# A change to a kernel

A Trainium2 kernel in Tile. Each change is traced through the code before it is run; then its result is given, and at the end why.

## The inputs

From the reference program:

~~~python
D_MODEL = 2048
BATCH = 1
SEQ = 256
DEPTH = 1
A_HEADS = 8
A_HEAD_DIM = 128
A_WIDTH = A_HEADS * A_HEAD_DIM
MOBA_BLOCK = 256
MOBA_TOPK = 3
MOBA_QBLOCK = 64
R_HEADS = 4
R_QK_DIM = 256
R_V_DIM = 512
R_QK_WIDTH = R_HEADS * R_QK_DIM
R_V_WIDTH = R_HEADS * R_V_DIM
R_CHUNK = 256
_FF_RAW = -(-8 * D_MODEL // 3)
D_FF = -(-_FF_RAW // 256) * 256
EPS = 1e-6
SEQ_ALIGN = 256
kernel_name = "moba_retention_gated_hybrid"
_drawn_inputs = setup_inputs
def setup_inputs(seed: int = 0) -> dict:
    key = jax.random.key(seed)
    ks = jax.random.split(key, 12)
    _, in_cols = _split_points()
    f32 = jnp.float32
    def w(k, shape, fan_in):
        return jax.random.normal(k, shape, f32) * (fan_in ** -0.5)
    def gain(k, shape):
        return 1.0 + 0.02 * jax.random.normal(k, shape, f32)
    return {
        "x": jax.random.normal(ks[0], (BATCH, SEQ, D_MODEL), f32),
        "w_in": w(ks[1], (DEPTH, D_MODEL, in_cols), D_MODEL),
        "w_o_attn": w(ks[2], (DEPTH, A_WIDTH, D_MODEL), A_WIDTH),
        "w_o_ret": w(ks[3], (DEPTH, R_V_WIDTH, D_MODEL), R_V_WIDTH),
        "w_out": w(ks[4], (DEPTH, D_MODEL, D_MODEL), D_MODEL),
        "q_norm": gain(ks[5], (DEPTH, A_HEAD_DIM)),
        "k_norm": gain(ks[6], (DEPTH, A_HEAD_DIM)),
        "norm_mix": gain(ks[7], (DEPTH, D_MODEL)),
        "norm_ffn": gain(ks[8], (DEPTH, D_MODEL)),
        "w_ffn_in": w(ks[9], (DEPTH, D_MODEL, 2 * D_FF), D_MODEL),
        "w_ffn_out": w(ks[10], (DEPTH, D_FF, D_MODEL), D_FF),
    }
def setup_inputs(seed=0):
    import zlib
    import numpy as np
    out = dict(_drawn_inputs(seed))
    spreads = {}
    factors = {'q_norm': 8.0, 'k_norm': 8.0, 'norm_mix': 3.675, 'norm_ffn': 4.09}
    for name, (base, spread) in spreads.items():
        noise = np.random.default_rng([zlib.crc32(name.encode()), seed]).standard_normal(out[name].shape)
        drawn = base * np.exp(spread * noise) if base else spread * noise
        out[name] = __import__('jax').numpy.asarray(drawn.astype(out[name].dtype))
    for name, factor in factors.items():
        out[name] = (out[name] * factor).astype(out[name].dtype)
    return out
~~~

## The kernel

This version passes the check below.

~~~python
import math
from contextlib import ExitStack
import concourse.bass as bass
import concourse.tile as tile
from concourse import mybir
from concourse._compat import with_exitstack
from concourse.masks import make_identity
F32 = mybir.dt.float32
F32R = mybir.dt.float32r
AF = mybir.ActivationFunctionType
ALU = mybir.AluOpType
AX = mybir.AxisListType
PSUM = bass.MemoryType.PSUM
P = 128
S = 256
NB = S // P
D = 2048
NK = D // P
NC = 512
AH, AD = 8, 128
RH, RD, RV = 4, 256, 512
FF = 5632
NJ = FF // NC
NF = FF // P
EPS = 1e-6
FAR = 1e30
LOAD_KT = 4
PARTS = (3, 3, 3, 2)
PLAIN = (0, 2, 4, 6, 9)
FIRST = 4
WARM = 9
SPLIT_KT = 2
LOAD_AHEAD = 8
SPLIT_AHEAD = 3
MOVE = 9
@with_exitstack
def hybrid_layer_kernel(ctx, tc, xt, x, w_in, w_oa, w_or, w_out, qg, kg, gm, gf, w_fi, w_fo, out):
    nc = tc.nc
    const = ctx.enter_context(tc.tile_pool(name="const", bufs=1))
    big = ctx.enter_context(tc.tile_pool(name="big", bufs=1))
    wp = ctx.enter_context(tc.tile_pool(name="wp", bufs=1))
    ep = ctx.enter_context(tc.tile_pool(name="ep", bufs=1))
    sp = ctx.enter_context(tc.tile_pool(name="sp", bufs=1))
    dr = ctx.enter_context(tc.tile_pool(name="dr", bufs=1, space=bass.MemoryType.DRAM))
    att_scope = ExitStack()
    at = att_scope.enter_context(tc.tile_pool(name="at", bufs=1))
    ps = ctx.enter_context(tc.tile_pool(name="ps", bufs=1, space=PSUM))
    count = [0]
    def nm(s):
        count[0] += 1
        return f"{s}_{count[0]}"
    def unit(dt=F32R, shape=(P, 2048)):
        return big.tile(list(shape), dt, tag="u", bufs=14, name=nm("u"))
    def pair():
        return ep.tile([P, NB, NC], F32, tag="e", bufs=5, name=nm("e"))
    def small(w):
        return sp.tile([P, w], F32, tag="s", bufs=24, name=nm("s"))
    def bank():
        return ps.tile([P, NC], F32, tag="sd", bufs=4, name=nm("sd"))
    def split(hi, lo, src, scale=None):
        if scale is None:
            nc.scalar.activation(hi, src, AF.Copy)
            nc.vector.tensor_tensor(lo, src, hi, op=ALU.subtract)
        else:
            nc.scalar.activation(hi, src, AF.Copy, scale=scale)
            nc.vector.scalar_tensor_tensor(lo, src, scale, hi, op0=ALU.mult, op1=ALU.subtract)
    def mm3(o, lhs, rhs, start=True, stop=True):
        (lh, ll), (rh, rl) = lhs, rhs
        nc.tensor.matmul(o, lh, rh, start=start, stop=False)
        nc.tensor.matmul(o, lh, rl, start=False, stop=False)
        nc.tensor.matmul(o, ll, rh, start=False, stop=stop)
    def rsqrt(a, w):
        r = small(w)
        t = small(w)
        nc.scalar.activation(r, a, AF.Sqrt)
        nc.vector.reciprocal(r, r)
        nc.vector.tensor_tensor(t, r, r, op=ALU.mult)
        nc.vector.tensor_tensor(t, t, a, op=ALU.mult)
        nc.vector.tensor_scalar(t, t, -0.5, 1.5, op0=ALU.mult, op1=ALU.add)
        nc.vector.tensor_tensor(r, r, t, op=ALU.mult)
        return r
    groups = []
    raws = {}
    extra = []
    def raw_tile(key, small_=False):
        if small_:
            raws[key] = extra[0].tile([P, SPLIT_KT, NC], F32, tag="raw2", bufs=4, name=nm("raw"))
        else:
            raws[key] = wp.tile([P, LOAD_KT, NC], F32, tag="raw", bufs=3, name=nm("raw"))
        return raws[key]
    newest = {}
    def traced():
        return nc.cur_bb.bb.instructions[-1]
    def split_weights(hi, lo, src):
        nc.scalar.activation(hi, src, AF.Copy)
        newest["hi"] = traced()
        nc.vector.tensor_tensor(lo, src, hi, op=ALU.subtract)
        newest["lo"] = traced()
    def in_turn(fn, *a):
        with tc.issue_after(newest["hi"]), tc.issue_after(newest["lo"]):
            fn(*a)
    def wparts():
        return [wp.tile([P, SPLIT_KT, NC], F32R, tag=x, bufs=SPLIT_AHEAD + 1, name=nm("w" + x)) for x in ("hi", "lo")]
    def load_tiles(t, k0, step, w, kts, a, ln):
        n = len(kts)
        d = kts[1] - kts[0] if n > 1 else 1
        src = w[kts[0] * P:(kts[-1] + 1) * P, a:a + ln].rearrange("(k p) n -> p k n", p=P)[:, ::d, :]
        nc.sync.dma_start(t[:, k0:k0 + (n - 1) * step + 1:step, :], src)
    def plain(w, cols, kts, lhs, evac, before=None, load_kt=LOAD_KT, end=0.0):
        ci = nm("c")
        st = {}
        begin = not groups
        out_groups = []
        def load(i):
            if (ci, i) in raws:
                return
            t = raw_tile((ci, i), load_kt == SPLIT_KT)
            step = 1 if begin and i < FIRST else SPLIT_KT if begin else load_kt
            n_all = len(kts[i:i + load_kt])
            for k in range(0, n_all, step):
                kk = kts[i + k:i + min(k + step, n_all)]
                c0 = 0
                for a, ln in cols:
                    load_tiles(t[:, :, c0:c0 + ln], k, 1, w, kk, a, ln)
                    c0 += ln
                if begin:
                    load_xt(kk[0], len(kk))
        def split_(j, n):
            if begin:
                for k in range(n):
                    split_xt(j + k)
            hi, lo = st[j] = wparts()
            o = j % load_kt
            split_weights(hi[:, 0:n, :], lo[:, 0:n, :], raws[ci, j - o][:, o:o + n, :])
        def mm(j, n):
            if j == 0:
                if before:
                    before()
                st["acc"] = [ps.tile([P, NC], F32, tag="pm", bufs=4, name=nm("pm")) for _ in range(NB)]
            hi, lo = st.pop(j)
            for b in range(NB):
                bs = slice(b * P, (b + 1) * P)
                for i in range(n):
                    lh, ll = lhs(kts[j + i])
                    mm3(st["acc"][b], (lh[:, bs], ll[:, bs]), (hi[:, i, :], lo[:, i, :]),
                        start=j + i == 0, stop=j + i == len(kts) - 1)
            if j + n == len(kts):
                evac(st.pop("acc"))
        j = 0
        while j < len(kts):
            n = 1 if begin and j < FIRST else SPLIT_KT
            out_groups.append((lambda i=j - j % load_kt: load(i), lambda j=j, n=n: split_(j, n), lambda j=j, n=n: mm(j, n), 2, 2.72,
                               1.22 + (end if j + n == len(kts) else 0)))
            j += n
        return out_groups
    def strassen(w, ca, cb, evac):
        ci = nm("c")
        st = {}
        k1 = lambda kk: kk // 2 * 4 + kk % 2
        out_groups = []
        def sd():
            return ps.tile([P, NC], F32, tag="sd", bufs=4, name=nm("sd"))
        def pm():
            return ps.tile([P, NC], F32, tag="pm", bufs=4, name=nm("pm"))
        def first_load(i, n):
            if (ci, i, n) not in raws:
                k = k1(4 * i + 2 * n)
                load_tiles(raw_tile((ci, i, n), True), 0, 1, w, [k, k + 1], ca, NC)
        def first_split(i, n):
            hi, lo = st["f", i, n] = wparts()
            split_weights(hi, lo, raws[ci, i, n])
        def first_mm(i, n):
            if i == 0 and n == 0:
                st["P"] = pm()
            hi, lo = st.pop(("f", i, n))
            for k in range(2):
                kk = 4 * i + 2 * n + k
                mm3(st["P"], lhs_s("A11", kk), (hi[:, k, :], lo[:, k, :]), start=kk == 0, stop=kk == NK // 2 - 1)
            if i == 1 and n == 1:
                st["c"] = pair()
                nc.scalar.activation(st["c"][:, 0, :], st.pop("P"), AF.Copy)
        def load(kk):
            if (ci, "m", kk) in raws:
                return
            t = raw_tile((ci, "m", kk))
            k = k1(kk)
            load_tiles(t, 0, 3, w, [k, k + 2], ca, NC)
            load_tiles(t, 1, 1, w, [k, k + 2], cb, NC)
        def split_(kk, g):
            t = raws[ci, "m", kk]
            hi, lo = st[kk, g] = wparts()
            if g == 0:
                nc.vector.tensor_tensor(t[:, 0:2, :], t[:, 0:3:2, :], t[:, 1:2, :].to_broadcast([P, 2, NC]), op=ALU.add)
                split_weights(hi, lo, t[:, 2:4, :])
                nc.vector.tensor_tensor(t[:, 2, :], t[:, 0, :], t[:, 2, :], op=ALU.add)
                nc.vector.tensor_tensor(t[:, 3, :], t[:, 2, :], t[:, 3, :], op=ALU.add)
            elif g == 1:
                split_weights(hi, lo, t[:, 0:2, :])
            else:
                split_weights(hi, lo, t[:, 2:4, :])
        def mm(kk, g):
            if kk == 0 and g == 0:
                for x in "YTWZ":
                    st[x] = sd()
                for x in "XV":
                    st[x] = pm()
            hi, lo = st.pop((kk, g))
            todo = ((("S4", "T"), ("A12", "Y")), (("S1", "W"), ("S3", "V")), (("S2", "X"), ("A22", "Z")))[g]
            for i, (a, x) in enumerate(todo):
                mm3(st[x], lhs_s(a, kk), (hi[:, i, :], lo[:, i, :]), start=kk == 0, stop=kk == NK // 2 - 1)
            if kk == NK // 2 - 1 and g == 2:
                evac(st)
        for i in range(2):
            for n in range(2):
                out_groups.append((lambda i=i, n=n: first_load(i, n), lambda i=i, n=n: first_split(i, n), lambda i=i, n=n: first_mm(i, n), 1, 1.36, 1.22))
        for kk in range(NK // 2):
            for g in range(3):
                out_groups.append((lambda kk=kk: load(kk), lambda kk=kk, g=g: split_(kk, g), lambda kk=kk, g=g: mm(kk, g), 1, 1.36,
                                   3.82 if g == 0 else 8.2 if kk == NK // 2 - 1 and g == 2 else 1.22))
        return out_groups
    def mixed(a, b, lead, tail):
        r = b[:lead]
        b, end = b[lead:len(b) - tail], b[len(b) - tail:]
        share = sum(g[5] for g in a + b) / sum(g[4] for g in a + b)
        late = 0.0
        a, b = list(a), list(b)
        while a or b:
            g = (b if b and (late > 0 or not a) else a).pop(0)
            late += g[5] - share * g[4]
            r.append(g)
        return r + end
    jobs = []
    now = [0]
    def later(d, fn, *a):
        count[0] += 1
        jobs.append((now[0] + 2 * d, count[0], fn, a))
    def run_jobs(upto):
        while True:
            due = [j for j in jobs if j[0] <= upto]
            if not due:
                return
            j = min(due, key=lambda j: j[:2])
            jobs.remove(j)
            j[2](*j[3])
    g_mix = const.tile([P, NK], F32, name="g_mix")
    g_ffn = const.tile([P, NK], F32, name="g_ffn")
    nc.gpsimd.dma_start(g_mix, gm)
    zero = const.tile([P, NC], mybir.dt.bfloat16, name="zero")
    nc.vector.memset(zero, 0.0)
    warm = small(4)
    nc.scalar.activation(warm, zero[:, 0:4], AF.Copy)
    wb = bank()
    for _ in range(WARM):
        nc.tensor.matmul(wb, zero[:, 0:P], zero, start=True, stop=True)
    xtv = xt.rearrange("p (k s) -> p k s", s=S)
    hT = [(unit(shape=(P, 8, S)), unit(shape=(P, 8, S))) for _ in range(2)]
    xraw = {}
    def load_xt(kt, n):
        if kt % 4 == 0:
            xraw[kt // 4] = pair().rearrange("p b (k s) -> p (b k) s", s=S)
        nc.sync.dma_start(xraw[kt // 4][:, kt % 4:kt % 4 + n, :], xtv[:, kt:kt + n, :])
    def split_xt(kt):
        h, l = hT[kt // 8]
        split(h[:, kt % 8, :], l[:, kt % 8, :], xraw[kt // 4][:, kt % 4, :], scale=g_mix[:, kt:kt + 1])
    def lhs_h(kt):
        h, l = hT[kt // 8]
        return h[:, kt % 8, :], l[:, kt % 8, :]
    ident = at.tile([P, P], F32, name="ident")
    rel = at.tile([P, 3 * P], F32, name="rel")
    dec = at.tile([P, RH, S], F32, name="dec")
    gqk = const.tile([P, 2], F32, name="gqk")
    rstd = const.tile([P, NB], F32, name="rstd")
    rstd_q = const.tile([P, NB], F32, name="rstd_q")
    rstd_n = const.tile([P, NB], F32, name="rstd_n")
    rstd_c = const.tile([P, NB], F32, name="rstd_c")
    rstd2 = const.tile([P, NB], F32, name="rstd2")
    ss = const.tile([P, NB], F32, name="ss")
    ss2 = const.tile([P, NB, 4], F32, name="ss2")
    def build_consts():
        nc.gpsimd.dma_start(g_ffn, gf)
        nc.gpsimd.dma_start(gqk[:, 0:1], qg)
        nc.gpsimd.dma_start(gqk[:, 1:2], kg)
        make_identity(nc, ident)
        nc.gpsimd.iota(rel[:, 0:P], pattern=[[-1, P]], base=0, channel_multiplier=1, allow_small_or_imprecise_dtypes=True)
        nc.gpsimd.iota(rel[:, P:3 * P], pattern=[[-1, 2 * P]], base=P, channel_multiplier=1, allow_small_or_imprecise_dtypes=True)
        nc.gpsimd.affine_select(out=rel[:, 0:P], in_=rel[:, 0:P], compare_op=ALU.is_ge, fill=FAR, base=0,
                                pattern=[[-1, P]], channel_multiplier=1)
        nc.gpsimd.affine_select(out=rel[:, P:3 * P], in_=rel[:, P:3 * P], compare_op=ALU.is_ge, fill=FAR, base=P,
                                pattern=[[-1, 2 * P]], channel_multiplier=1)
        d = pair()[:, 0, 0:S]
        nc.gpsimd.iota(d, pattern=[[1, S]], base=0, channel_multiplier=-1, allow_small_or_imprecise_dtypes=True)
        for h in range(RH):
            nc.scalar.activation(dec[:, h, :], d, AF.Exp, scale=math.log(1.0 - 2.0 ** (-5.0 - h)))
            nc.gpsimd.affine_select(out=dec[:, h, :], in_=dec[:, h, :], compare_op=ALU.is_ge, fill=0.0, base=0,
                                    pattern=[[1, S]], channel_multiplier=-1)
    xrow = {}
    def load_x():
        for b in range(NB):
            xrow[b] = unit(F32)
            nc.sync.dma_start(xrow[b], x[b * P:(b + 1) * P, :])
    def stats():
        for b in range(NB):
            t = unit(F32)
            nc.scalar.activation(t, xrow[b], AF.Square, accum_out=ss[:, b:b + 1])
        a = small(NB)
        nc.vector.tensor_scalar(a, ss, 1.0 / D, EPS, op0=ALU.mult, op1=ALU.add)
        r = rsqrt(a, NB)
        nc.vector.tensor_copy(rstd, r)
        nc.vector.tensor_scalar(rstd_q, r, AD ** -0.5, None, op0=ALU.mult)
        nc.vector.tensor_tensor(rstd_n, r, r, op=ALU.mult)
        nc.vector.tensor_scalar(rstd_c, rstd_n, RD ** -0.5, None, op0=ALU.mult)
        nc.vector.tensor_scalar(rstd_n, rstd_n, 1.0 / AD, None, op0=ALU.mult)
        xrow.clear()
        nc.gpsimd.tensor_tensor(gqk[:, 0:1], gqk[:, 0:1], gqk[:, 1:2], op=ALU.mult)
    def split4(hi, lo, src, scale, i):
        k = slice(2 * i, 2 * i + 2)
        if isinstance(scale, list):
            for j in (2 * i, 2 * i + 1):
                split(hi[:, j, :], lo[:, j, :], src[:, j, :], scale[j])
        else:
            split(hi[:, k, :], lo[:, k, :], src[:, k, :], scale)
    def transposed(d, tok, hi, lo, scale=None):
        raw = pair().rearrange("p b (k s) -> p (b k) s", s=S)
        for f in range(4):
            later(d + f, transposed_rows, tok, raw, f)
        for i in range(2):
            later(d + 4 + i, split4, hi, lo, raw, scale, i)
    def moved(d, tok, hi, lo, gains=None, sums=None, direct=False):
        raw = pair().rearrange("p b c -> p (b c)").rearrange("p (q b k t) -> p q b k t", q=4, b=NB, t=32)
        if not direct:
            later(d, moved_rows, tok, pair(), raw)
            later(d + MOVE, in_turn, moved_split, raw, hi, lo, gains, sums)
        else:
            for f in range(4):
                later(d + f, direct_rows, tok, raw, f)
            later(d + 4, in_turn, moved_split, raw, hi, lo, gains, sums)
    def moved_read(d, raw):
        nc.gpsimd.dma_start(raw.rearrange("p q b k t -> p q (b k t)"), d.rearrange("q p x -> p q x"))
    def direct_rows(tok, raw, f):
        for q in range(4):
            i = tok[q * 32:(q + 1) * 32].rearrange("p b (k f) -> p b k f", f=P)
            nc.vector.transpose(raw[f * 32:(f + 1) * 32, q], i[:, :, :, f * 32:(f + 1) * 32])
    def moved_rows(tok, tr, raw):
        tr = tr.rearrange("p b c -> p (b c)")
        o = tr.rearrange("p (g b k t) -> p b k g t", g=4, b=NB, t=32)
        i = tok.rearrange("p b (k g t) -> p b k g t", g=4, t=32)
        for b in range(NB):
            nc.vector.transpose(o[:, b], i[:, b])
        d = dr.tile([4, P, 2 * P], F32, tag="d", bufs=4, name=nm("d"))
        for q in range(4):
            nc.gpsimd.dma_start(d[q].rearrange("(g j) x -> j g x", j=32),
                            tr[q * 32:(q + 1) * 32].rearrange("j (g x) -> j g x", g=4))
        later(3, moved_read, d, raw)
    def moved_split(raw, hi, lo, gains, sums):
        tiles = raw.rearrange("p q b k t -> p b k q t")
        if gains is not None:
            for k in range(4):
                nc.scalar.activation(raw[:, :, :, k], raw[:, :, :, k], AF.Copy, scale=gains[k])
            f = pair().rearrange("p b (f k s) -> p (b f) k s", f=2, s=P)
            sum_forms(lambda h, b: tiles[:, b, 2 * h:2 * h + 2], f)
        for b in range(NB):
            split(*[x.rearrange("p k (b q t) -> p b k q t", b=NB, t=32)[:, b] for x in (hi, lo)], tiles[:, b])
        if gains is not None:
            split(*sums, f)
    def sum_forms(a, f):
        f = [f[:, i].rearrange("p k (q t) -> p k q t", t=32) for i in range(4)]
        nc.vector.tensor_tensor(f[0], a(0, 1), a(1, 1), op=ALU.subtract)
        nc.vector.tensor_tensor(f[2], a(0, 0), a(0, 1), op=ALU.subtract)
        nc.vector.tensor_tensor(f[1], f[0], a(0, 0), op=ALU.subtract)
        nc.vector.tensor_tensor(f[3], f[1], a(1, 0), op=ALU.add)
    def transposed_rows(tok, raw, f):
        o = raw[f * 32:(f + 1) * 32].rearrange("p k (b q t) -> p b k q t", b=NB, t=32)
        for q in range(4):
            i = tok[q * 32:(q + 1) * 32].rearrange("p b (k f) -> p b k f", f=P)
            nc.vector.transpose(o[:, :, :, q, :], i[:, :, :, f * 32:(f + 1) * 32])
    oaT = [unit(shape=(P, AH, S)) for _ in range(2)]
    def lhs_oa(kt):
        return oaT[0][:, kt, :], oaT[1][:, kt, :]
    att = {}
    def ev_qk(a, is_k):
        def f(pm):
            A = att.setdefault(a, {})
            tok = pair()
            ssq = small(NB * 4)
            for b in range(NB):
                nc.scalar.activation(tok[:, b, :], pm[b], AF.Copy)
            q2 = pair()
            nc.vector.tensor_tensor(q2, tok, tok, op=ALU.mult)
            nc.vector.tensor_reduce(ssq, q2.rearrange("p b (h d) -> p (b h) d", d=AD), axis=AX.X, op=ALU.add)
            for b in range(NB):
                nc.vector.tensor_scalar(ssq[:, b * 4:(b + 1) * 4], ssq[:, b * 4:(b + 1) * 4],
                                        rstd_n[:, b:b + 1], EPS, op0=ALU.mult, op1=ALU.add)
            r = rsqrt(ssq, NB * 4)
            rr = sp.tile([P, NB * 4], F32, tag="rr", bufs=4, name=nm("rr"))
            for b in range(NB):
                nc.vector.tensor_scalar(rr[:, b * 4:(b + 1) * 4], r[:, b * 4:(b + 1) * 4],
                                        (rstd if is_k else rstd_q)[:, b:b + 1], None, op0=ALU.mult)
            if is_k:
                t3 = tok.rearrange("p b (h d) -> p (b h) d", d=AD)
                nc.vector.tensor_tensor(t3, t3, rr.unsqueeze(2).to_broadcast([P, NB * 4, AD]), op=ALU.mult)
            else:
                A["rq"] = rr
            u = unit(shape=(P, 2, 4, S))
            A["k" if is_k else "q"] = u
            transposed(3 if is_k else 2, tok, u[:, 0], u[:, 1], gqk[:, 0:1] if is_k else None)
        return f
    def ev_va(a):
        def f(pm):
            A = att[a]
            u = unit(shape=(P, 2, NB, NC))
            for b in range(NB):
                split(u[:, 0, b, :], u[:, 1, b, :], pm[b], rstd[:, b:b + 1])
            A["v"] = u
            for h in range(4):
                later(2 + 2 * h, att_scores, a, h)
        return f
    def att_scores(a, h):
        A = att[a]
        hh = a * 4 + h
        e = pair()
        bias = e[:, 0, 0:3 * P]
        nc.gpsimd.tensor_scalar(bias, rel, -(0.5 ** (hh + 1)), None, op0=ALU.mult)
        q, k = A["q"], A["k"]
        t = bank()
        for b in range(NB):
            o = t[:, b * P:b * P + (b + 1) * P]
            mm3(o, (q[:, 0, h, b * P:(b + 1) * P], q[:, 1, h, b * P:(b + 1) * P]),
                (k[:, 0, h, 0:(b + 1) * P], k[:, 1, h, 0:(b + 1) * P]))
        p = e[:, 1, 0:3 * P]
        mx = small(2)
        sm = small(2)
        for b in range(NB):
            c = slice(b * P, b * P + (b + 1) * P)
            nc.vector.scalar_tensor_tensor(p[:, c], t[:, c], A["rq"][:, b * 4 + h:b * 4 + h + 1], bias[:, c],
                                           op0=ALU.mult, op1=ALU.add)
            nc.vector.tensor_reduce(mx[:, b:b + 1], p[:, c], axis=AX.X, op=ALU.max)
        nc.vector.tensor_scalar(mx, mx, -1.0, None, op0=ALU.mult)
        for b in range(NB):
            c = slice(b * P, b * P + (b + 1) * P)
            nc.scalar.activation(p[:, c], p[:, c], AF.Exp, bias=mx[:, b:b + 1], accum_out=sm[:, b:b + 1])
        nc.vector.reciprocal(sm, sm)
        for b in range(NB):
            c = slice(b * P, b * P + (b + 1) * P)
            nc.vector.tensor_scalar(p[:, c], p[:, c], sm[:, b:b + 1], None, op0=ALU.mult)
        later(4, att_t, a, h, p)
    def att_t(a, h, p):
        t = bank()
        for i, c in enumerate((0, 1, 2)):
            nc.tensor.transpose(t[:, i * P:(i + 1) * P], p[:, c * P:(c + 1) * P], ident)
        pt = [at.tile([P, 3 * P], F32R, tag="pt", bufs=4, name=nm("pt")) for _ in range(2)]
        split(pt[0], pt[1], t[:, 0:3 * P])
        later(2, att_pv, a, h, pt)
    def att_pv(a, h, pt):
        v = att[a]["v"]
        hs = slice(h * AD, (h + 1) * AD)
        t = bank()
        mm3(t[:, 0:S], (v[:, 0, 0, hs], v[:, 1, 0, hs]), (pt[0][:, 0:S], pt[1][:, 0:S]), stop=False)
        mm3(t[:, P:S], (v[:, 0, 1, hs], v[:, 1, 1, hs]), (pt[0][:, S:3 * P], pt[1][:, S:3 * P]), start=False)
        hh = a * 4 + h
        split(oaT[0][:, hh, :], oaT[1][:, hh, :], t[:, 0:S])
    orT = {}
    def lhs_or(kt):
        h, l = orT[kt // 8]
        return h[:, kt % 8, :], l[:, kt % 8, :]
    ret = {}
    def ev_rqk(h):
        def f(pm):
            R = ret.setdefault(h, {})
            tok = pair()
            for b in range(NB):
                nc.scalar.activation(tok[:, b, :], pm[b], AF.Copy)
            u = unit(shape=(P, 2, 4, S))
            R["qk"] = u
            transposed(2, tok, u[:, 0], u[:, 1])
        return f
    def ev_rv(h):
        def f(pm):
            R = ret[h]
            u = unit(shape=(P, 2, NB, NC))
            for b in range(NB):
                split(u[:, 0, b, :], u[:, 1, b, :], pm[b])
            R["v"] = u
            later(1, ret_inner, h)
        return f
    def ret_inner(h):
        u = ret[h]["qk"]
        t = bank()
        for j in range(NB):
            o = t[:, 0:S] if j == 0 else t[:, S:S + P]
            for d in range(2):
                mm3(o, (u[:, 0, 2 + d, j * P:(j + 1) * P], u[:, 1, 2 + d, j * P:(j + 1) * P]),
                    (u[:, 0, d, j * P:S], u[:, 1, d, j * P:S]), start=(d == 0), stop=(d == 1))
        p = pair()[:, 0, 0:3 * P]
        for j in range(NB):
            c = slice(0, S) if j == 0 else slice(S, S + P)
            nc.vector.scalar_tensor_tensor(p[:, c], t[:, c], rstd_c[:, j:j + 1], dec[:, h, 0:S - j * P],
                                           op0=ALU.mult, op1=ALU.mult)
        pt = [at.tile([P, 3 * P], F32R, tag="pt", bufs=4, name=nm("pt")) for _ in range(2)]
        split(pt[0], pt[1], p)
        later(2, ret_out, h, pt)
    def ret_out(h, pt):
        v = ret[h]["v"]
        y = pair()
        st = small(NB * 6)
        mv = sp.tile([P, NB, 2], F32, tag="mv", bufs=4, name=nm("mv"))
        for b in range(NB):
            t = bank()
            for j in range(b + 1):
                c = slice(b * P, (b + 1) * P) if j == 0 else slice(S, S + P)
                mm3(t, (pt[0][:, c], pt[1][:, c]), (v[:, 0, j, :], v[:, 1, j, :]), start=(j == 0), stop=(j == b))
            e = y[:, b, :]
            nc.scalar.activation(e, t, AF.Copy, scale=rstd[:, b:b + 1])
            nc.vector.bn_stats(st[:, b * 6:(b + 1) * 6], e)
            nc.vector.bn_aggr(mv[:, b, :], st[:, b * 6:(b + 1) * 6])
        va = small(NB)
        nc.vector.tensor_scalar(va, mv[:, :, 1], EPS, None, op0=ALU.add)
        r = rsqrt(va, NB)
        for b in range(NB):
            nc.vector.tensor_scalar(y[:, b, :], y[:, b, :], mv[:, b, 0:1], r[:, b:b + 1], op0=ALU.subtract, op1=ALU.mult)
        ret[h]["y"] = y
    def ev_gr(h):
        def f(pm):
            y = ret[h]["y"]
            t = pair()
            for b in range(NB):
                nc.scalar.activation(t[:, b, :], pm[b], AF.Silu, scale=rstd[:, b:b + 1])
            nc.vector.tensor_tensor(y, y, t, op=ALU.mult)
            if h % 2 == 0:
                orT[h // 2] = [unit(shape=(P, 8, S)) for _ in range(2)]
            hi, lo = orT[h // 2]
            k = slice(h % 2 * 4, h % 2 * 4 + 4)
            moved(1, y, hi[:, k, :], lo[:, k, :])
        return f
    gates = {}
    def ev_gate(n, which):
        def f(pm):
            t = pair()
            for b in range(NB):
                nc.scalar.activation(t[:, b, :], pm[b], AF.Sigmoid, scale=rstd[:, b:b + 1])
            gates[n, which] = t
        return f
    def ev_o(n, which):
        def f(pm):
            t = gates[n, which]
            for b in range(NB):
                nc.vector.tensor_tensor(t[:, b, :], pm[b], t[:, b, :], op=ALU.mult)
            if which == "r":
                ta = gates.pop((n, "a"))
                gates.pop((n, "r"))
                nc.vector.tensor_tensor(t, t, ta, op=ALU.add)
                if n % 2 == 0:
                    mT[n // 2] = [unit(shape=(P, 8, S)) for _ in range(2)]
                hi, lo = mT[n // 2]
                k = slice(n % 2 * 4, n % 2 * 4 + 4)
                moved(0 if n == 3 else 1, t, hi[:, k, :], lo[:, k, :], direct=n == 3)
        return f
    mT = {}
    def lhs_m(kt):
        h, l = mT[kt // 8]
        return h[:, kt % 8, :], l[:, kt % 8, :]
    x1T = {}
    x1 = {}
    def load_x_cols(n):
        def f():
            x1[n] = pair()
            nc.sync.dma_start(x1[n], x[:, n * NC:(n + 1) * NC].rearrange("(b p) n -> p b n", p=P))
        return f
    def ev_out(n):
        def f(pm):
            xc = x1.pop(n)
            t = pair()
            for b in range(NB):
                nc.vector.tensor_tensor(xc[:, b, :], pm[b], xc[:, b, :], op=ALU.add)
                nc.scalar.activation(t[:, b, :], xc[:, b, :], AF.Square, accum_out=ss2[:, b, n:n + 1])
            nc.sync.dma_start(out[:, n * NC:(n + 1) * NC].rearrange("(b p) n -> p b n", p=P), xc)
            if n % 2 == 0:
                x1T[n // 2] = [unit(shape=(P, 8, S)) for _ in range(2)]
                sT[n // 2] = [unit(shape=(P, 2, 4, 2, P)) for _ in range(2)]
            hi, lo = x1T[n // 2]
            k = slice(n % 2 * 4, n % 2 * 4 + 4)
            moved((1, 1, 2, 0)[n], xc, hi[:, k, :], lo[:, k, :], [g_ffn[:, n * 4 + j:n * 4 + j + 1] for j in range(4)],
                  [x[:, n % 2] for x in sT[n // 2]], n > 1)
            if n == 3:
                a = small(NB)
                nc.vector.tensor_reduce(a, ss2, axis=AX.X, op=ALU.add)
                nc.vector.tensor_scalar(a, a, 1.0 / D, EPS, op0=ALU.mult, op1=ALU.add)
                r = rsqrt(a, NB)
                nc.vector.tensor_copy(rstd2, r)
        return f
    def lhs_x1(kt):
        h, l = x1T[kt // 8]
        return h[:, kt % 8, :], l[:, kt % 8, :]
    sT = {}
    def lhs_s(which, kk):
        if which[0] == "S":
            return [t[:, kk // 2 % 2, int(which[1]) - 1, kk % 2, :] for t in sT[kk // 4]]
        b, h = int(which[1]) - 1, int(which[2]) - 1
        return [t[:, b * P:(b + 1) * P] for t in lhs_x1(kk // 2 * 4 + 2 * h + kk % 2)]
    hid = {}
    sil = {}
    def ev_g(j):
        def f(pm):
            t = pair()
            for b in range(NB):
                nc.scalar.activation(t[:, b, :], pm[b], AF.Silu, scale=rstd2[:, b:b + 1])
            sil[j] = t
        return f
    def ev_u(j):
        def f(pm):
            t = sil.pop(j)
            for b in range(NB):
                nc.vector.scalar_tensor_tensor(t[:, b, :], pm[b], rstd2[:, b:b + 1], t[:, b, :], op0=ALU.mult, op1=ALU.mult)
            hidden(j, t)
        return f
    def hidden(j, t):
        hid[j] = unit(shape=(P, 2, 4, S))
        moved(1, t, hid[j][:, 0], hid[j][:, 1], direct=j == NJ - 1)
    def ev_gu(j):
        def f(st):
            c = st["c"]
            sl = pair()
            h = pair()
            add, sub = ALU.add, ALU.subtract
            tt = nc.vector.tensor_tensor
            def gate(b):
                nc.scalar.activation(sl[:, b, :], sl[:, b, :], AF.Silu, scale=rstd2[:, b:b + 1])
            def step0():
                tt(c[:, 1, :], st["X"], c[:, 0, :], op=add)
                tt(sl[:, 0, :], st["Y"], c[:, 0, :], op=add)
                gate(0)
            def step1():
                tt(h[:, 1, :], st["V"], c[:, 1, :], op=add)
                tt(sl[:, 1, :], st["Z"], h[:, 1, :], op=add)
                gate(1)
            def step2():
                tt(c[:, 1, :], st["W"], c[:, 1, :], op=sub)
                tt(h[:, 1, :], st["W"], h[:, 1, :], op=sub)
                tt(h[:, 0, :], st["T"], c[:, 1, :], op=add)
            def step3():
                for b in range(NB):
                    nc.vector.scalar_tensor_tensor(h[:, b, :], h[:, b, :], rstd2[:, b:b + 1], sl[:, b, :], op0=ALU.mult, op1=ALU.mult)
                hidden(j, h)
            step0()
            later(0.5, step1)
            later(1, step2)
            later(2, step3)
        return f
    def lhs_hid(kt):
        return hid[kt // 4][:, 0, kt % 4, :], hid[kt // 4][:, 1, kt % 4, :]
    def ev_fo(n):
        def f(pm):
            t = pair()
            for b in range(NB):
                nc.scalar.activation(t[:, b, :], pm[b], AF.Copy)
                nc.gpsimd.dma_start(out[b * P:(b + 1) * P, n * NC:(n + 1) * NC], t[:, b, :], accum_op=ALU.add)
        return f
    so_far = {}
    def load_out_cols(n):
        def f():
            so_far[n] = pair()
            nc.sync.dma_start(so_far[n], out[:, n * NC:(n + 1) * NC].rearrange("(b p) n -> p b n", p=P))
        return f
    def ev_fo_last(n):
        def f(pm):
            t = so_far.pop(n)
            for b in range(NB):
                nc.vector.tensor_tensor(t[:, b, :], pm[b], t[:, b, :], op=ALU.add)
                nc.sync.dma_start(out[b * P:(b + 1) * P, n * NC:(n + 1) * NC], t[:, b, :])
        return f
    K = list(range(NK))
    one = lambda a: [(a, NC)]
    for a in range(2):
        groups += plain(w_in, one(a * NC), K, lhs_h, ev_qk(a, False))
        groups += plain(w_in, one(1024 + a * NC), K, lhs_h, ev_qk(a, True))
        groups += plain(w_in, one(2048 + a * NC), K, lhs_h, ev_va(a))
    for h in range(RH):
        groups += plain(w_in, [(3072 + h * RD, RD), (4096 + h * RD, RD)], K, lhs_h, ev_rqk(h))
        groups += plain(w_in, one(5120 + h * RV), K, lhs_h, ev_rv(h))
        groups += plain(w_in, one(7168 + h * RV), K, lhs_h, ev_gr(h))
    for n in range(4):
        groups += plain(w_in, one(9216 + n * NC), K, lhs_h, ev_gate(n, "a"))
        groups += plain(w_in, one(11264 + n * NC), K, lhs_h, ev_gate(n, "r"))
        groups += plain(w_oa, one(n * NC), list(range(AH)), lhs_oa, ev_o(n, "a"))
        groups += plain(w_or, one(n * NC), K, lhs_or, ev_o(n, "r"))
    for n in range(4):
        groups += plain(w_out, one(n * NC), K, lhs_m, ev_out(n), before=load_x_cols(n))
    n_mix = len(groups)
    j0 = 0
    fo = []
    for p in PARTS + (0,):
        heavy, light = [], []
        for j in range(j0, j0 + p):
            if j in PLAIN:
                light += plain(w_fi, one(j * NC), K, lhs_x1, ev_g(j), load_kt=SPLIT_KT, end=0.7) + plain(w_fi, one(FF + j * NC), K, lhs_x1, ev_u(j), load_kt=SPLIT_KT, end=4.2)
            else:
                heavy += strassen(w_fi, j * NC, FF + j * NC, ev_gu(j))
        groups += mixed(heavy, light + fo, 8 if j0 == 0 else 0, 8 if j0 + p == NJ and p else 0)
        fo = []
        for n in range(4):
            last = j0 + p == NJ
            fo += plain(w_fo, one(n * NC), list(range(4 * j0, 4 * (j0 + p))), lhs_hid, ev_fo_last(n) if last else ev_fo(n),
                        before=load_out_cols(n) if last else None, load_kt=SPLIT_KT, end=0.0)
        j0 += p
    NG = len(groups)
    for g in range(NG + SPLIT_AHEAD):
        for gg in range(g, min(g + (LOAD_AHEAD if g < n_mix else 14), NG)):
            groups[gg][0]()
        if g == 5:
            build_consts()
        if g == 7:
            load_x()
        if g == 11:
            stats()
        if g < NG:
            groups[g][1]()
        m = g - SPLIT_AHEAD
        if m < 0:
            continue
        now[0] += groups[m][3]
        if m == n_mix - 20:
            att_scope.close()
            extra.append(ctx.enter_context(tc.tile_pool(name="extra", bufs=1)))
        groups[m][2]()
        run_jobs(now[0])
    assert not jobs
def kernel(x, w_in, w_o_attn, w_o_ret, w_out, q_norm, k_norm, norm_mix, norm_ffn, w_ffn_in, w_ffn_out):
    import numpy as np
    import concourse.bacc as bacc
    from concourse.bass_utils import run_bass_kernel_spmd
    c = np.ascontiguousarray
    x2 = np.asarray(x)[0]
    arrays = {
        "xt": c(x2.T.reshape(NK, P, S).transpose(1, 0, 2).reshape(P, NK * S)),
        "x": c(x2),
        "w_in": c(np.asarray(w_in)[0]),
        "w_oa": c(np.asarray(w_o_attn)[0]),
        "w_or": c(np.asarray(w_o_ret)[0]),
        "w_out": c(np.asarray(w_out)[0]),
        "qg": c(np.asarray(q_norm).reshape(AD, 1)),
        "kg": c(np.asarray(k_norm).reshape(AD, 1)),
        "gm": c(np.asarray(norm_mix).reshape(NK, P).T),
        "gf": c(np.asarray(norm_ffn).reshape(NK, P).T),
        "w_fi": c(np.asarray(w_ffn_in)[0]),
        "w_fo": c(np.asarray(w_ffn_out)[0]),
    }
    nc = bacc.Bacc("TRN2", target_bir_lowering=False, num_devices=1)
    args = [nc.dram_tensor(f"in_{k}", a.shape, mybir.dt.from_np(a.dtype), kind="ExternalInput").ap()
            for k, a in arrays.items()]
    args.append(nc.dram_tensor("out_0", (S, D), F32, kind="ExternalOutput").ap())
    with tile.TileContext(nc) as tc:
        hybrid_layer_kernel(tc, *args)
    r = run_bass_kernel_spmd(nc, [{f"in_{k}": a for k, a in arrays.items()}], core_ids=[0])
    return r.results[0]["out_0"].reshape(1, S, D)
~~~

## The check

Each version is built for the chip and then run in the instruction-level simulator with its race detector on. The run must end, and the outputs must be finite and agree with the reference within bounds. A version can fail by a data race, a semaphore race, a deadlock, NaN or inf, wrong values, a read of memory that it has not written, or a refusal by the build. The simulator fills memory that was never written with NaN and refuses most reads of bytes that still belong to an earlier tile. Tile gives a tile its slot at its first write; tiles of one tag take their slots in the order in which the code first writes them, while other ready work may be reordered; a deadlock over slots is found when the kernel is built.

## Change 1, to the kernel above

~~~diff
--- before.py
+++ after.py
@@ -332,8 +332,8 @@
             later(d + MOVE, in_turn, moved_split, raw, hi, lo, gains, sums)
         else:
             for f in range(4):
-                later(d + f, direct_rows, tok, raw, f)
-            later(d + 4, in_turn, moved_split, raw, hi, lo, gains, sums)
+                later(d + f, in_turn, direct_rows, tok, raw, f)
+            later(d + 5, in_turn, moved_split, raw, hi, lo, gains, sums)
     def moved_read(d, raw):
         nc.gpsimd.dma_start(raw.rearrange("p q b k t -> p q (b k t)"), d.rearrange("q p x -> p q x"))
     def direct_rows(tok, raw, f):
@@ -560,6 +560,12 @@
         return h[:, kt % 8, :], l[:, kt % 8, :]
     x1T = {}
     x1 = {}
+    def norm2():
+        a = small(NB)
+        nc.vector.tensor_reduce(a, ss2, axis=AX.X, op=ALU.add)
+        nc.vector.tensor_scalar(a, a, 1.0 / D, EPS, op0=ALU.mult, op1=ALU.add)
+        r = rsqrt(a, NB)
+        nc.vector.tensor_copy(rstd2, r)
     def load_x_cols(n):
         def f():
             x1[n] = pair()
@@ -581,11 +587,7 @@
             moved((1, 1, 2, 0)[n], xc, hi[:, k, :], lo[:, k, :], [g_ffn[:, n * 4 + j:n * 4 + j + 1] for j in range(4)],
                   [x[:, n % 2] for x in sT[n // 2]], n > 1)
             if n == 3:
-                a = small(NB)
-                nc.vector.tensor_reduce(a, ss2, axis=AX.X, op=ALU.add)
-                nc.vector.tensor_scalar(a, a, 1.0 / D, EPS, op0=ALU.mult, op1=ALU.add)
-                r = rsqrt(a, NB)
-                nc.vector.tensor_copy(rstd2, r)
+                later(8, norm2)
         return f
     def lhs_x1(kt):
         h, l = x1T[kt // 8]
~~~

### Trace

1. The diff, in order.
   - `moved`, direct branch: the four `direct_rows` jobs now run through `in_turn`. This adds ordering edges behind the newest weight split on ScalarE and VectorE. It touches `tok` and `raw`, both tag "e".
   - Same branch: `moved_split` moves from `d + 4` to `d + 5`. It touches `raw`, the `hi`/`lo` slices of `x1T`, `mT` or `hid`, and `sT` when gains are given.
   - New function `norm2`: the lines that reduce `ss2` and write `rstd2`. It uses one `small(NB)`, two more inside `rsqrt`, and the const tile `rstd2`.
   - `ev_out(3)`: those lines are removed and replaced by `later(8, norm2)`.

2. Clock of the job list. `later(d, ...)` stores due time `now[0] + 2 * d`. In the main loop the order for group m is `now[0] += groups[m][3]`, then `groups[m][2]()`, then `run_jobs(now[0])`. A job due exactly at the current time therefore runs after that group's matmuls and evacuation are written. Plain groups carry 2 and Strassen groups carry 1.

3. `in_turn` on `direct_rows`. `issue_after(newest["hi"])` and `issue_after(newest["lo"])` only add NoSync edges from instructions traced on the engine of the named instruction. `direct_rows` issues `nc.vector.transpose`, so the "lo" edge (VectorE) applies and the "hi" edge (ScalarE) finds nothing. Can the edge point forwards? `newest["lo"]` was traced earlier, by an earlier `split_weights` call, so the edge points back in program order. Can that earlier split be waiting for these transposes? Its slots in tags "hi" and "lo" are released by matmuls of groups at least as old as those still ahead in program order. The newest split belongs to group m + 3, with `SPLIT_AHEAD + 1` = 4 slots, so it needs the matmuls of group m - 1 done. Those precede the job, and they read activations written by earlier jobs. No cycle is visible.

4. `moved_split` at `d + 5`: is each target written before its first reader is traced? Let N be `now` when `ev_out(3)` runs in group n_mix - 1.
   - n = 3, d = 0: `direct_rows` at N, N+2, N+4, N+6, `moved_split` at N+10. It runs after group n_mix + 4.
   - The first eight groups after n_mix come from `mixed(heavy, light + fo, 8, 0)` with `j0 == 0` and p = 3. `light` begins with `plain(w_fi, one(0), K, lhs_x1, ev_g(0), load_kt=SPLIT_KT)`: 16 k tiles, two per group, so 8 groups of 2 ticks. Kt 12 and 13 are read in group n_mix + 6, after group n_mix + 4. In order.
   - n = 2, d = 2: `ev_out(2)` ran at N - 16, so `moved_split` is due at N - 16 + 14 = N - 2. Kt 8 is read in group n_mix + 4. In order.

5. Direct `mT` for n = 3, d = 0. `ev_o(3, "r")` evacuates at some time M, split at M + 10, after the fifth following group. The following `w_out` n = 0 job reads kt 12 in its seventh group (kts two per group). In order.

6. Direct `hid[10]`. `ev_gu(10)` evacuates at time E, `step3` is due at E + 4, and `moved` with d = 1 puts the split 12 ticks later, at E + 16. `tail` is 8 for the round with p = 2, since `j0 + p == NJ`, so 8 plain groups (16 ticks) follow at the least. Then the last `w_fo` work starts with kts 36 to 39, two groups, 4 more ticks. Kt 40 is read at E + 22 at the earliest. The split at E + 16 precedes it. `assert not jobs` holds too: this job runs well before the last group.

7. `norm2` operands. `tensor_reduce` of `ss2`, `tensor_scalar`, `rsqrt` and `tensor_copy` are the operations removed from `ev_out`, on the same engines. `ss2` has all four columns written by `accum_out=ss2[:, b, n:n + 1]` before it. "small" has 24 slots, and the moved calls add no extra one. No fault here.

8. Who reads `rstd2` first? The suspicion is that `later(8, norm2)` lands after a reader. The due time is N + 16. Readers are `ev_g`, `ev_u`, and `gate` and `step3` in `ev_gu`.
   - `r = b[:lead]` with lead 8 puts all eight groups of `ev_g(0)` first, indices n_mix to n_mix + 7.
   - First trip, group n_mix: `now` = N + 2. Middle trip, group n_mix + 3: N + 8. Group n_mix + 6: N + 14, `run_jobs(N + 14)` does not take `norm2`.
   - Last trip, group n_mix + 7: `now` = N + 16. `groups[m][2]()` runs first. There j = 14, n = 2, `j + n == len(kts)` is 16 == 16, so `evac` calls `ev_g(0)`, which traces `nc.scalar.activation(t[:, b, :], pm[b], AF.Silu, scale=rstd2[:, b:b + 1])` for b = 0 and 1. Only afterwards does `run_jobs(N + 16)` call `norm2`.

9. Could something else have written `rstd2` earlier? It is allocated by `const.tile([P, NB], F32, name="rstd2")` with no memset. `stats` writes `rstd`, `rstd_q`, `rstd_n` and `rstd_c` only. The sole writer is `nc.vector.tensor_copy(rstd2, r)`, now inside `norm2`. In the former code that line ran inside `ev_out(3)`, at N, eight groups before the read. Dependencies follow program order, so the later write becomes a write after the read and cannot supply it.

10. Does a later reader see good data? `ev_u(0)` ends 8 or more groups on and finds `rstd2` written. Only the two activations of `ev_g(0)` read it too early, by exactly one place in the loop body.

11. Weighing. The reordered transposes and the later split keep every reader after its writer. The removed block leaves `rstd2` without any written byte, and with a tile that has had no first write, at the ScalarE read in `ev_g(0)`. This is fixed by trace order and holds on every schedule. The forecast is a read of never-written memory, met at the scale operand; NaN in the Silu output would be its consequence if the read itself were let through.

Verdict before the run: it reads memory that it has not written, or goes out of bounds (chance of passing: 3 in 100).

### Result

The version read memory that it had not written, or went out of bounds.

~~~text
RuntimeError: Attempt to read data for sbuf tensor rstd2_107 (id: 22) accessed memory that's uninitialized
~~~

## Trying a fix

Steps 8 and 9 found this fault: the message's `rstd2_107` is the const tile `rstd2`, read as scale by `ev_g(0)` before `norm2` at N+16. The write must be traced by N+14. `later(7, norm2)` supplies that and keeps the deferral.

~~~diff
--- before.py
+++ after.py
@@ -588,5 +588,5 @@
                   [x[:, n % 2] for x in sT[n // 2]], n > 1)
             if n == 3:
-                later(8, norm2)
+                later(7, norm2)
         return f
     def lhs_x1(kt):
~~~

`norm2` now runs at N+14, after group n_mix + 6 and one group before `ev_g(0)` reads `rstd2`; all other readers come later. `ss2` is complete at N, and the splits at N-2 and N+10 stay ahead. No tile is added. The failing version already built, so a slot deadlock is unlikely. The remaining risk is a fault after the first stop, chiefly around the later split of `hid[10]`, whose E+16 precedes its reader, at E+22 at the earliest. Chance of passing: 94 in 100.

The patched version passed the check.

The patched version passed, so the run confirms that writing `rstd2` one group earlier suffices, and that the later split of `hid[10]` brings no fault in the simulator; it was not run on a chip. The patch cures the fault and adds no ordering beyond that. It gives up one group of the deferral, two ticks, and keeps `norm2` as a delayed job.

## Why change 1 failed

The deciding rule, that a read depends only on writes traced before it, comes from the language and the code: a job traced after an evacuation cannot supply it. In the kernel before the change the write stood inside `ev_out(3)`, eight groups ahead of its first reader, so no tick count mattered. A chip would be harmed: the scale would hold whatever bytes lay there, giving a wrong gate for j = 0 (not run).

The trace in hindsight. Step 8 decided it, and step 9 adds that no other line writes `rstd2`. Recounted, the split and read times of steps 4, 5 and 6 hold (N + 10, N - 2, M + 10, E + 16 against readers at N + 14, N + 10, M + 14, and E + 22 at the earliest).

Step 1 is false in "ordering edges behind the newest weight split on ScalarE and VectorE" for `direct_rows`: it issues only `nc.vector.transpose`, so only the VectorE edge arises, as step 3 says. Step 9 is false in the word "only" of its sentence on `stats`, which also writes `ss` and `gqk[:, 0:1]`; none of its writes is to `rstd2`, so the finding stands.

The patched version keeps the `in_turn` edges and `d + 5`, which settles for the build and simulator the slot-cycle doubt of step 3, answered there only by "No cycle is visible".

To carry over. When a write that a reader needs is moved into a delayed job, compute its due tick and the tick of the first such reader, and on a tie check whether the loop runs evacuations or jobs first.
